# A change to a kernel

A Trainium2 kernel in raw Bass. Each change is traced through the code before it is run; then its result is given, and at the end why.

## The inputs

From the reference program:

~~~python
D_MODEL = 1024
BATCH = 1
SEQ = 256
DEPTH = 4
CHUNK = 64
QBLOCK = 128
ROPE_THETA = 10000.0
NORM_EPS = 1e-6
N_MIXERS = 3
A_HEADS = 8
A_QK_DIM = 64
A_V_DIM = 2 * A_QK_DIM
A_WIDTH = A_HEADS * A_V_DIM
A_QK_WIDTH = A_HEADS * 2 * A_QK_DIM
A_IN = 2 * A_QK_WIDTH + A_WIDTH + A_WIDTH
B_WIDTH = D_MODEL
B_CONV = 31
B_IN = 3 * B_WIDTH
C_HEADS = 8
C_NOPE = 128
C_ROPE = 64
C_QK = C_NOPE + C_ROPE
C_V = 128
C_Q_LORA = 256
C_KV_LORA = 128
C_WIDTH = C_HEADS * C_V
C_IN = C_Q_LORA + C_KV_LORA + C_ROPE + C_WIDTH
N_A = (DEPTH + 2) // 3
N_B = (DEPTH + 1) // 3
N_C = DEPTH // 3
DEPTH_2 = 2
N_EVEN = (DEPTH_2 + 1) // 2
N_ODD = DEPTH_2 // 2
N_Q_HEADS = 8
N_KV_HEADS = 2
HEAD_DIM = 64
Q_GROUP = N_Q_HEADS // N_KV_HEADS
WINDOW = 128
ATTN_BLOCK = 128
ALIBI_MAX = 8.0
CONV_WIDTH_B = D_MODEL // 2
CONV_GROUPS_B = 8
CONV_K_B = 3
Q_DIM = N_Q_HEADS * HEAD_DIM
KV_DIM = N_KV_HEADS * HEAD_DIM
EVEN_IN = Q_DIM + 2 * KV_DIM + 3 * CONV_WIDTH_B
EVEN_MIX = Q_DIM + CONV_WIDTH_B
def setup_inputs(seed=0):
    out = dict(first_inputs(seed))
    for name, value in second_inputs(seed + 1).items():
        if name != "x":
            out[name + "_2"] = value
    return out
def setup_inputs(seed=0):
    import zlib
    import numpy as np
    out = dict(_drawn_inputs(seed))
    spreads = {}
    factors = {'a_norm_g': 3.728,
     'a_q_norm_g': 4.632,
     'a_k_norm_g': 5.767,
     'a_sub_norm_g': 5.764,
     'b_norm_g': 5.924,
     'b_b_in': 8.0,
     'b_conv_b': 8.0,
     'b_ln_g': 8.0,
     'b_ln_b': 8.0,
     'c_norm_g': 5.523,
     'c_cq_norm_g': 8.0,
     'c_ckv_norm_g': 8.0,
     'c_q_norm_g': 8.0,
     'c_k_norm_g': 7.915,
     'norm_mix_2': 3.826,
     'norm_ffn_2': 21.504,
     'hy_q_gain_2': 64.0,
     'hy_k_gain_2': 64.0,
     'hy_sinks_2': 43.152,
     'rg_conv_b_2': 30.162,
     'rg_gate_a_b_2': 64.0,
     'rg_gate_x_b_2': 64.0}
    for name, (base, spread) in spreads.items():
        noise = np.random.default_rng([zlib.crc32(name.encode()), seed]).standard_normal(out[name].shape)
        drawn = base * np.exp(spread * noise) if base else spread * noise
        out[name] = __import__('jax').numpy.asarray(drawn.astype(out[name].dtype))
    for name, factor in factors.items():
        out[name] = (out[name] * factor).astype(out[name].dtype)
    return out
~~~

## The kernel

This version passes the check below. Parts that the changes do not touch are left out, as marked.

~~~python
from contextlib import ExitStack
import numpy as np
import concourse.bass as bass
from concourse import mybir
ALU = mybir.AluOpType
ACT = mybir.ActivationFunctionType
F32 = mybir.dt.float32
F32R = mybir.dt.float32r
I32 = mybir.dt.int32
U32 = mybir.dt.uint32
AX = mybir.AxisListType.X
P = 128
SEQ = 256
TILES = SEQ // P
D = 1024
KC = D // P
EPS = 1e-6
MASKED = -1e30
A_HEADS, A_QK, A_V = 8, 64, 128
A_LAMBDA_INIT = (0.8 - 0.6 * float(np.exp(-0.3 * 0)), 0.8 - 0.6 * float(np.exp(-0.3 * 3)))
CHUNK = 64
CONV_TAPS = 31
C_HEADS, C_NOPE, C_ROPE, C_V = 8, 128, 64, 128
# ... lines 24 to 26 left out
H_HEADS, H_KV_HEADS, H_DIM = 8, 2, 64
H_WINDOW = 128
H_CONV = 512
H_TAPS = 3
R_HEADS = 8
R_TAPS = 4
# ... lines 33 to 38 left out
RAW = 6
SPLIT = 3
# ... lines 41 to 73 left out
    half = A_QK // 2
# ... lines 75 to 98 left out
class Banks:
# ... lines 100 to 106 left out
    def plan(self, name, ring=0, parts=False):
        n = self.turns[ring]
        self.turns[ring] += 1
        self.at[name] = (ring + n % 4, n // 4)
        self.order[name] = len(self.order)
        if parts:
            self.in_parts[name] = len(self.in_parts)
    def again(self, name, before):
        bank, use = self.at[before]
        self.at[name] = (bank, use + 1)
class Steps:
    def __init__(self, eng, sem):
        self.eng, self.sem, self.done = eng, sem, 0
    def link(self, instruction):
        self.done = self.done + 1
        instruction.then_inc(self.sem, 1)
        self.eng.wait_ge(self.sem, self.done)
# ... lines 124 to 130 left out
        before = A_FIRST[n - 1]
# ... lines 132 to 155 left out
            order.append(("output", g))
    return order
def piece_name(layer, piece):
    kind, u, half, t = piece
    return (layer, kind, 2 * u + t)
# ... lines 161 to 173 stand in the diff
    return [
        ("low", 0), ("low", 1), gate(0, 0, 0), gate(0, 0, 1), ("lowturn", 0), ("lowturn", 1), gate(0, 1, 0),
        ("kv", 0), ("kv", 1), ("q", 0), ("q", 1), gate(0, 1, 1), ("kv", 2), ("kv", 3), ("kturn", 0), ("kturn", 1),
        ("q", 2), ("q", 3), gate(1, 0, 0), ("qturn", 0), ("qturn", 1), ("kv", 4), ("kv", 5), ("kturn", 2), ("kturn", 3),
        gate(1, 0, 1), ("kv", 6), ("kv", 7), ("qturn", 2), ("qturn", 3), ("q", 4), ("q", 5), ("kturn", 4), ("kturn", 5),
# ... lines 179 to 240 left out
    first, last = [("gates", h) for h in range(4)], [("gates", h) for h in range(4, R_HEADS)]
# ... lines 242 to 258 left out
    last = FF_STEPS - 1
# ... lines 260 to 284 left out
def plan_banks():
    banks = Banks()
# ... lines 287 to 290 left out
        for kind, i in a_attention_order():
# ... lines 292 to 304 left out
        for kind, i in h_order() + h_attention_order():
# ... lines 306 to 325 left out
    def c_all(layer):
        for kind, i in c_order() + c_attention_order():
# ... lines 328 to 336 left out
            elif kind == "values":
                if i % GROUP == 0:
                    banks.plan((layer, "values", i // GROUP), Banks.LONG)
            else:
                banks.plan((layer, kind, i), parts=kind in ("lowturn", "output"))
    def out(layer):
        for i in range(4):
            banks.plan((layer, "out", i), Banks.LONG)
            if layer in RAW_NORM and i == 1:
                for part in range(2):
                    banks.plan(("norm", RAW_NORM[layer], part), parts=True)
    def in_order(layer, order):
        for kind, i in order:
            banks.plan((layer, kind, i), Banks.LONG if kind == "turn" else Banks.SHORT)
    norm(0)
    in_order("a0", a_order())
    a_attention("a0")
    norm(1)
    for kind, i in b_order():
# ... lines 356 to 361 stand in the diff
    norm(3)
    in_order("a1", a_order())
    a_attention("a1")
    norm(4)
    h_all("h")
    norm(5)
    for kind, j, t in ffn_order():
        if kind != "down":
            banks.plan(("ffn", kind, j, t), parts=kind == "turn")
    out("ffn")
    norm(6)
    for kind, i in r_order():
        banks.plan(("r", kind, i), Banks.LONG if kind == "y" else Banks.SHORT)
    for i in range(4):
        banks.plan(("r", "out", i), Banks.LONG)
# ... lines 377 to 385 left out
    for kind, j in moe_order():
        if kind != "index" and kind not in DOWN:
            banks.plan(("moe", kind, j), parts=kind in ("gather", "turn"))
    for half in range(2):
# ... lines 390 to 397 left out
    def __init__(self, src, shape, last, step, plain=False):
        self.src, self.shape, self.last, self.step, self.plain = src, shape, last, step, plain
# ... lines 400 to 403 left out
def plan_granules(w, banks):
    granules, first = [], {}
    halves = 0
# ... lines 407 to 417 left out
        last = (layer, kind, 2 * u + 1) if half == 1 else halves
        granules.append(Granule(rows(a, 4 * half, 4 * half + 4, col, 512), (4, 512), last, banks.ticks[(layer, kind, u, half)] - 1))
    def in_pieces(a, layer, kind, u):
        for half in range(2):
            in_piece(a, layer, kind, u, half, 512 * u)
    def whole(a, col, n, last, plain=False):
        granules.append(Granule(rows(a, 0, a.shape[0] // P, col, n), (a.shape[0] // P, n), last, banks.order[last], plain))
# ... lines 425 to 427 left out
    for layer in ("a0", "b", "c", "a1", "h", "ffn", "r"):
        first[layer] = len(granules)
        if layer[0] == "a":
            j = int(layer[1])
            for u in A_FIRST:
                halved(w["a_w_in"][j], 512 * u, 512, [(layer, "product", 2 * u), (layer, "product", 2 * u + 1)])
            for u in A_BESIDE:
                in_pieces(w["a_w_in"][j], layer, "product", u)
            for n in range(2):
# ... lines 437 to 443 stand in the diff
            halved(a, 0, C_HEAD_IN, [(layer, "low", 0), (layer, "low", 1)])
            for half in range(2):
                in_piece(a, layer, "gate", 0, half, C_HEAD_IN)
            whole(w["c_w_uq"][0], 0, 4 * C_QK, (layer, "q", 3))
            whole(w["c_w_ukv"][0], 0, C_HEADS * (C_NOPE + C_V), (layer, "kv", 7))
            in_piece(a, layer, "gate", 1, 0, C_HEAD_IN + 512)
            whole(w["c_w_uq"][0], 4 * C_QK, 4 * C_QK, (layer, "q", 7))
# ... lines 451 to 500 left out
    for before, granule in zip(granules, granules[1:]):
# ... lines 502 to 509 left out
    def rearrange(self, pattern, **sizes):
        return Parts(self.high.rearrange(pattern, **sizes), self.low.rearrange(pattern, **sizes))
class Buffers:
    pass
class Core:
    def __init__(self, nc, ctx, w, consts, const_at, out, banks, plan):
        self.nc, self.w, self.consts, self.out = nc, w, consts, out
        self.banks = banks
        self.granules, self.first_granule, self.halves = plan
# ... lines 519 to 522 left out
        def sem(name):
            return ctx.enter_context(nc.semaphore(name))
        self.psum = ctx.enter_context(nc.psum_tensor("psum", [P, 8, 512], F32))
        self.raw = sb("raw", [P, RAW, GRANULE])
# ... lines 527 to 530 left out
        self.hT = Parts(sb("hT_high", [P, KC, SEQ], F32R), sb("hT_low", [P, KC, SEQ], F32R))
# ... lines 532 to 547 left out
        self.ident, self.before, self.ones, self.mean = const("ident"), const("before"), const("ones"), const("mean")
# ... lines 549 to 581 left out
        self.first = small(TILES * 2)
        self.gap, self.both = small(TILES), small(TILES)
        self.share = small(TILES * 2)
        self.chosen = small(TILES * N_EXPERTS).rearrange("p (t e) -> p t e", t=TILES)
        self.weight = small(TILES * N_EXPERTS).rearrange("p (t e) -> p t e", t=TILES)
# ... lines 587 to 599 left out
        self.landed = [sem(f"granule_landed_{i}") for i in range(RAW)]
# ... lines 601 to 640 left out
        self.h_gated = sem("h_gated")
        self.h_high_ready = sem("h_high_ready")
        self.h_mixed = sem("h_mixed")
        self.b_gate_ready = sem("b_gate_ready")
        self.b_pair_done = sem("b_pair_done")
# ... lines 646 to 651 stand in the diff
        self.b_diagonals = sem("b_diagonals")
        self.b_gated = sem("b_gated")
        self.b_high_ready = sem("b_high_ready")
        self.b_mixed = sem("b_mixed")
        self.h_q_staged = sem("h_q_staged")
# ... lines 657 to 683 left out
    def carve(self, *shape):
        n = int(np.prod(shape))
        a = self.arena[:, self.carved:self.carved + n]
        self.carved += n
        assert self.carved <= ARENA
        if len(shape) == 2:
            return a.rearrange("p (a b) -> p a b", a=shape[0])
        if len(shape) == 3:
            return a.rearrange("p (a b c) -> p a b c", a=shape[0], b=shape[1])
        return a
    def bank(self, name):
        return self.psum[:, self.banks.at[name][0], :]
    def take(self, pe, name, more=0):
        b, use = self.banks.at[name]
        if use > 0:
            pe.wait_ge(self.freed[b], use + more)
    def fill(self, matmul, name):
        matmul.then_inc(self.filled[self.banks.at[name][0]], 1)
    def wait_filled(self, eng, name, more=0):
        b, use = self.banks.at[name]
        eng.wait_ge(self.filled[b], use + 1 + more)
    def release(self, instruction, name):
        instruction.then_inc(self.freed[self.banks.at[name][0]], 1)
    def wait_released(self, eng, name, more=0):
        b, use = self.banks.at[name]
        eng.wait_ge(self.freed[b], use + 1 + more)
    def wait_part(self, eng, name, more=0):
        eng.wait_ge(self.part_ready, self.banks.in_parts[name] + 1 + more)
    def wait_landed(self, eng, g):
        eng.wait_ge(self.landed[g % RAW], 16 * (g // RAW + 1))
# ... lines 714 to 718 left out
    def column(self, name, c, row=0):
        r = VECTOR_ROWS[name][0] + row
        return self.vecs[:, c, r:r + 1]
# ... lines 722 to 731 left out
def sync_weights(k, sp):
# ... lines 733 to 735 left out
    for g, granule in enumerate(k.granules):
# ... lines 737 to 748 left out
        sp.dma_start(k.raw[:, g % RAW, 0:c * n], k.w["weights"][g][:, 0:c * n]).then_inc(k.landed[g % RAW], 16)
def ahead(k, eng, name, limit=None):
    engine = "act" if eng is k.nc.scalar else "dve"
    step = name if isinstance(name, int) else k.banks.order[name]
    while k.split_so_far[engine] < len(k.granules):
        g = k.split_so_far[engine]
        granule = k.granules[g]
        if not granule.plain:
            n = granule.number
            if n >= SPLIT and split_granules(k)[n - SPLIT].step >= step:
                return
            if g >= RAW and k.granules[g - RAW].plain and k.granules[g - RAW].step >= step:
                return
            if engine == "act":
                if n >= SPLIT:
                    k.wait_used(eng, split_granules(k)[n - SPLIT].last)
                k.wait_landed(eng, g)
            split(k, eng, n % SPLIT, g % RAW, granule.shape[0] * granule.shape[1], granule.number)
            if limit is not None:
                limit -= 1
                if limit == 0:
                    k.split_so_far[engine] += 1
                    return
        k.split_so_far[engine] += 1
def split_granules(k):
    return [granule for granule in k.granules if not granule.plain]
def split(k, eng, slot, raw_slot, n, number):
    high, low, raw = k.high[:, slot, 0:n], k.low[:, slot, 0:n], k.raw[:, raw_slot, 0:n]
    if eng is k.nc.scalar:
        eng.activation(high, raw, ACT.Copy).then_inc(k.high_ready, 1)
    else:
        eng.wait_ge(k.high_ready, number + 1)
        eng.tensor_tensor(low, raw, high.bitcast(F32), ALU.subtract).then_inc(k.low_ready, 1)
def split_first_piece(k, eng, g):
# ... lines 783 to 785 left out
    for c in range(4):
        high, low, raw = (a[:, g, n * c:n * (c + 1)] for a in (k.high, k.low, k.raw))
        if eng is k.nc.scalar:
            eng.activation(high, raw, ACT.Copy).then_inc(k.first_high if c < 3 else k.high_ready, 1)
        else:
# ... lines 791 to 794 left out
            eng.tensor_tensor(low, raw, high.bitcast(F32), ALU.subtract).then_inc(k.first_low if c < 3 else k.low_ready, 1)
# ... lines 796 to 808 left out
def one_pass(pe, out, lhs, rhs, start, stop):
    chunks = lhs.shape[1]
    for c in range(chunks):
        last = pe.matmul(out, lhs[:, c, :], rhs[:, c, :], start=start and c == 0, stop=stop and c == chunks - 1)
# ... lines 813 to 819 left out
def rope_tables(k, v, steps, tables, gain, tile_tables=True):
    half = A_QK // 2
# ... lines 822 to 827 left out
    steps = k.engine_steps["dve"]
# ... lines 829 to 884 left out
        last = act.activation(k.h[:, t, 512 * half:512 * (half + 1)], k.x[:, t, 512 * half:512 * (half + 1)], ACT.Square,
                              scale=float(D) ** -0.5, accum_out=k.half_ms[:, place:place + 1])
# ... lines 887 to 889 left out
    layer = [name for name in RAW_NORM if RAW_NORM[name] == n][0]
# ... lines 891 to 902 left out
def first_rows_squares(k, act, layer):
    for i in (0, 2):
        k.wait_released(act, (layer, "out", i))
    act.activation(k.h[:, 0, :], k.x[:, 0, :], ACT.Square, scale=float(D) ** -0.5, accum_out=k.ms[:, 0:1]).then_inc(k.tile_squares, 1)
def last_rows_squares(k, v, half):
    cols = slice(512 * half, 512 * (half + 1))
# ... lines 909 to 914 left out
        if k.banks.order[name] not in k.added:
# ... lines 916 to 921 left out
def tiled_scalar(k, act, n, x_from):
    at, layer = tiled_at(n), x_from[0][0]
# ... lines 924 to 933 left out
    for half in range(2):
        cols = slice(512 * half, 512 * (half + 1))
        act.activation(k.h[:, 1, cols], k.x[:, 1, cols], ACT.Copy, scale=k.rstd[:, 1:2]).then_inc(k.tile_scaled, 1)
def tiled_vector(k, v, n, x_from):
    layer = x_from[0][0]
# ... lines 939 to 945 left out
    at, steps = tiled_at(n), k.engine_steps["pool"]
# ... lines 947 to 971 left out
def norm_scalar(k, act, n, x_from):
# ... lines 973 to 980 left out
    if n == 0:
        act.wait_ge(k.x_landed[0], 16)
        act.activation(k.h[:, 0, :], k.x[:, 0, :], ACT.Square, scale=float(D) ** -0.5, accum_out=k.ms[:, 0:1]).then_inc(k.ms_ready, 1)
# ... lines 984 to 1056 left out
        steps = k.engine_steps["pool"]
# ... lines 1058 to 1064 left out
def inverse_root(k, pool, ms, rstd, ready, eps=EPS):
    n = ms.shape[1]
    k.engine_steps["pool"].link(pool.tensor_scalar(rstd, ms, eps, None, ALU.add))
    pool.tensor_tensor(rstd, rstd, k.neghalf[:, 0:n], ALU.pow).then_inc(ready, 1)
# ... lines 1069 to 1086 left out
def wait_normed(k, pe, parts):
    n, done = k.normed
    for i in range(done, parts):
        k.wait_released(pe, ("norm", n, i))
    k.normed = (n, max(done, parts))
def wait_high_normed(k, pe, parts):
    n, done = k.high_normed
# ... lines 1094 to 1096 left out
def products(k, pe, names, g, lhs, kc, n, first=0, halves=2, ready=None, turn=None):
    chunks = kc // halves
    columns = slice(first, first + n)
    for half in range(halves):
# ... lines 1101 to 1104 left out
        for t, name in enumerate(names):
# ... lines 1106 to 1109 left out
            for c in range(chunks):
                at = half * chunks + c
                if ready is not None and c % 2 == 0:
                    pe.wait_ge(ready[0], unit + c // 2 + 1)
# ... lines 1114 to 1128 left out
            for c in range(chunks):
                at = half * chunks + c
                if ready is not None and c % 2 == 0:
                    pe.wait_ge(ready[1], unit + c // 2 + 1)
# ... lines 1133 to 1146 left out
    for half in range(2):
        last = channel_half(k, pe, name, g, half)
# ... lines 1149 to 1159 left out
        last = pe.matmul(out, w.high[:, c, :], k.hT.low[:, c, :], start=False, stop=(c == KC - 1))
    return last
def out_tensor(k, pe, layer, ready=None):
# ... lines 1163 to 1170 left out
        if layer in RAW_NORM and i == 1:
# ... lines 1172 to 1177 left out
        if layer in RAW_NORM and n == 0:
# ... lines 1179 to 1205 left out
    b.gate = k.carve(TILES, A_HEADS * A_V)
    b.raw = k.h[:, 0, 0:512]
# ... lines 1208 to 1213 left out
    b.y, b.squares = b.q, b.squares2[:, 0, :]
    return b
def q_root(k, t, head, m, n=1):
    first = 8 * (2 * (head // 4) + t) + 2 * (head % 4) + m
# ... lines 1218 to 1222 left out
    kind, u, half, t = piece
# ... lines 1224 to 1238 left out
    last = one_pass(pe, k.bank(name), lhs.low, w.high, False, half == 1)
# ... lines 1240 to 1244 left out
    b, layer = a_buffers(k, j), f"a{j}"
    staged0 = STAGED[layer][1]
    n = 0
    for kind, i in a_order():
# ... lines 1249 to 1263 left out
def a_attention_tensor(k, pe, j, b):
    layer = f"a{j}"
# ... lines 1266 to 1268 left out
    for step, i in a_attention_order():
# ... lines 1270 to 1290 left out
        if step == "values":
            t, head = item(i)
            name = (layer, step, i // GROUP)
            if i % GROUP == 0:
                k.take(pe, name)
                k.wait_released(pe, (layer, "product", 8 + 2 * (head // 4) + t))
# ... lines 1297 to 1311 left out
    b, layer = a_buffers(k, j), f"a{j}"
    for kind, i in a_order():
        name = (layer, kind, i)
        bank = k.bank(name)
# ... lines 1316 to 1353 left out
def a_attention_scalar(k, act, j, b):
    layer = f"a{j}"
    probs, weights, turned = attention_buffers(k)
    base = ITEMS * ATTENTIONS[layer]
    for s in range(ITEMS + 5):
        for i in A_EVICT.get(s, ()):
            a_evict(k, act, layer, b, i)
        if s < ITEMS:
# ... lines 1362 to 1368 left out
            for m in range(2):
                last = act.activation(probs[:, s % 2, SEQ * m:SEQ * m + e], k.bank(name)[:, SEQ * m:SEQ * m + e], ACT.Exp,
                                      bias=low[:, m:m + 1], scale=q_root(k, t, head, m), accum_out=sums[m])
# ... lines 1372 to 1389 left out
        if s >= 8 and (s - 8) % GROUP == 0:
# ... lines 1391 to 1393 left out
            act.activation(k.yT.high[:, GROUP * half:GROUP * (half + 1), P * t:P * (t + 1)], src, ACT.Copy,
                           scale=k.column("a_sub_norm_g", 0, j)).then_inc(k.part_ready, 1)
# ... lines 1396 to 1398 left out
def a_attention_vector(k, v, j, b):
    layer = f"a{j}"
    steps = k.engine_steps["dve"]
    probs, weights, turned = attention_buffers(k)
    base = ITEMS * ATTENTIONS[layer]
    for s in range(ITEMS + 5):
# ... lines 1405 to 1426 left out
        if s >= 7 and (s - 7) % GROUP == 0 and g < 4:
# ... lines 1428 to 1430 left out
            k.wait_released(v, (layer, "product", 12 + 2 * half + t))
# ... lines 1432 to 1435 left out
            for h in range(GROUP):
                place, cols = GROUP * (g % 2) + h, slice(A_V * h, A_V * (h + 1))
# ... lines 1438 to 1443 left out
            v.wait_ge(steps.sem, steps.done)
            k.wait_released(v, name)
            v.sem_inc(k.staged, 1)
# ... lines 1447 to 1449 left out
        if s >= 8 and (s - 8) % GROUP == 0:
# ... lines 1451 to 1453 left out
            chunks, tile = slice(GROUP * half, GROUP * (half + 1)), slice(P * t, P * (t + 1))
# ... lines 1455 to 1463 left out
    b, layer = a_buffers(k, j), f"a{j}"
    steps = k.engine_steps["dve"]
# ... lines 1466 to 1500 left out
def rotate_raw(k, v, steps, squares, cos, sin, b, out, name):
    half = A_QK // 2
    def grouped(a):
        return a.rearrange("p (g d) -> p g d", g=8)
    raw, direct, swapped = grouped(k.bank(name)), grouped(b.direct), grouped(b.swapped)
    v.wait_ge(k.group_squares, squares)
    v.tensor_tensor(direct, raw, over_groups(cos, 8), ALU.mult).then_inc(steps.sem, 1)
    v.tensor_tensor(swapped[:, :, 0:half], raw[:, :, half:], over_groups(sin[:, 0:half], 8), ALU.mult).then_inc(steps.sem, 1)
    steps.done += 2
    k.release(v.tensor_tensor(swapped[:, :, half:], raw[:, :, 0:half], over_groups(sin[:, half:], 8), ALU.mult), name)
    v.wait_ge(steps.sem, steps.done)
    k.wait_released(v, name)
    v.tensor_tensor(grouped(out), direct, swapped, ALU.add).then_inc(k.staged, 1)
def rotate(k, v, steps, bank, rstd, groups, cos, sin, b, out, name):
    half = A_QK // 2
# ... lines 1516 to 1518 left out
    raw, direct, swapped = grouped(b.raw), grouped(b.direct), grouped(b.swapped)
# ... lines 1520 to 1526 left out
def a_pool(k, pool, j):
    b, layer = a_buffers(k, j), f"a{j}"
# ... lines 1529 to 1533 left out
    steps = k.engine_steps["pool"]
    for i in range(8):
        n = GROUP_MS[layer] + i
        pool.wait_ge(k.group_ms_ready, n + 1)
        cols = slice(8 * (i % 4), 8 * (i % 4 + 1))
        if i < 4:
            eps = k.half_eps[:, 2 + i % 2:3 + i % 2]
            inverse_root(k, pool, k.group_ms[:, cols], k.q_root[:, cols], k.group_rstd_ready, eps)
        else:
            eps = k.half_eps[:, i % 2:i % 2 + 1]
            inverse_root(k, pool, k.group_ms[:, cols], k.group_rstd[:, cols], k.group_rstd_ready, eps)
    eps = EPS / (1.0 - A_LAMBDA_INIT[j]) ** 2
    for g in range(4):
        cols = slice(GROUP * (g % 2), GROUP * (g % 2 + 1))
        sums, out_eps, rstd = k.first_sums[:, cols], k.out_eps[:, cols], k.out_rstd[:, cols]
# ... lines 1549 to 1551 left out
        steps.link(pool.tensor_tensor(rstd, out_eps, k.out_ms[:, cols], ALU.add))
        pool.tensor_tensor(rstd, rstd, k.neghalf[:, 0:GROUP], ALU.pow).then_inc(k.out_rstd_ready, 1)
def b_buffers(k):
    k.reset_arena()
    b = Buffers()
# ... lines 1557 to 1564 stand in the diff
    spare, rest = k.carve(n), k.h[:, :, :].rearrange("p t d -> p (t d)")
    b.rstd = rest[:, 0:SEQ]
    b.diagonals = [a.rearrange("p (c k q) -> p c k q", c=2, k=TENSOR_TAPS) for a in (spare, rest[:, SEQ:SEQ + n])]
    return b
def b_pool(k, pool):
    b = b_buffers(k)
    k.wait_filled(pool, ("norm", 1, 3))
    for pair in range(4):
        if pair >= 2:
            k.wait_filled(pool, ("b", "taps", pair - 2))
        for half in range(2):
            for tap in range(TENSOR_TAPS):
# ... lines 1577 to 1596 stand in the diff
            k.take(pe, name)
            for half in range(2):
                for tap in range(TENSOR_TAPS):
# ... lines 1600 to 1611 stand in the diff
    t, pair = B_UNITS[n]
# ... lines 1613 to 1623 stand in the diff
        for half in range(2):
            c, cols = 2 * pair + half, slice(SEQ * half, SEQ * (half + 1))
# ... lines 1626 to 1631 stand in the diff
        act.activation(b.squares[:, c, :], b.conv[:, c, :], ACT.Square).then_inc(k.b_squares_ready, 1)
    name = ("b", "squares")
    k.wait_filled(act, name)
    for t in range(TILES):
        tile = slice(P * t, P * (t + 1))
        act.activation(b.root[:, tile], k.bank(name)[:, tile], ACT.Sqrt, bias=k.b_eps).then_inc(k.b_root_ready, 1)
    act.wait_ge(k.b_root_ready, TILES)
    act.sem_inc(k.freed[k.banks.at[name][0]], 1)
    for n in range(len(B_UNITS) + 1):
        if n < len(B_UNITS):
            t, pair = B_UNITS[n]
            tile = slice(P * t, P * (t + 1))
            act.wait_ge(k.b_normed, n + 1)
            for c in (2 * pair, 2 * pair + 1):
                last = act.activation(b.squares[:, c, tile], b.conv[:, c, tile], ACT.Silu, scale=k.column("b_ln_g", c), bias=k.column("b_ln_b", c))
            last.then_inc(k.b_silu_ready, 1)
        if n >= 1:
# ... lines 1649 to 1654 stand in the diff
    steps = k.engine_steps["dve"]
# ... lines 1656 to 1661 stand in the diff
        k.wait_released(v, b_name)
        for half in range(2):
            c = 2 * pair + half
            cols = slice(SEQ * half, SEQ * (half + 1))
            last = v.scalar_tensor_tensor(b.padded[:, c, pad:], k.bank(a_name)[:, cols], k.column("b_b_in", c, 0),
                                          b.gate_in[:, pair % 2, cols], ALU.add, ALU.mult)
# ... lines 1668 to 1688 stand in the diff
            c = 2 * pair + half
            v.wait_ge(steps.sem, steps.done - 1 + half)
            last = v.tensor_tensor(b.conv[:, c, :], b.conv[:, c, :], k.bank(name)[:, SEQ * half:SEQ * (half + 1)], ALU.add)
# ... lines 1692 to 1698 stand in the diff
        taps(pair)
    ahead(k, v, ("b", "squares"))
    k.wait_filled(v, ("b", "sum"))
    for c in range(KC):
        v.tensor_tensor(b.conv[:, c, :], b.conv[:, c, :], k.bank(("b", "sum"))[:, 0:SEQ], ALU.subtract).then_inc(k.b_mean_gone, 1)
    v.wait_ge(k.b_mean_gone, KC)
    v.sem_inc(k.freed[k.banks.at[("b", "sum")][0]], 1)
    def root(t):
        tile = slice(P * t, P * (t + 1))
        v.wait_ge(k.b_root_ready, t + 1)
        steps.link(v.reciprocal(b.rstd[:, tile], b.root[:, tile]))
    def normed(n):
        part, t = unit_of(n), B_UNITS[n][0]
        v.tensor_tensor(b.conv[part], b.conv[part], over_groups(b.rstd[:, P * t:P * (t + 1)], 2), ALU.mult).then_inc(k.b_normed, 1)
    def gated(n):
        part = unit_of(n)
        v.wait_ge(k.b_silu_ready, n + 1)
        v.tensor_tensor(b.squares[part], b.squares[part], b.gate[part], ALU.mult).then_inc(k.b_gated, 1)
    def low(n):
        part = unit_of(n)
        v.wait_ge(k.b_high_ready, n + 1)
        v.tensor_tensor(k.yT.low[part], b.squares[part], k.yT.high[part].bitcast(F32), ALU.subtract).then_inc(k.b_mixed, 1)
# ... lines 1721 to 1739 left out
    b.gate = k.carve(TILES, C_WIDTH)
# ... lines 1741 to 1743 left out
    b.squares = k.carve(2, 512)
# ... lines 1745 to 1756 left out
    kind, u, half, t = piece
# ... lines 1758 to 1775 left out
    last = one_pass(pe, k.bank(name), lhs.low, w.high, False, half == 1)
# ... lines 1777 to 1783 left out
    for kind, i in c_order():
# ... lines 1785 to 1788 left out
        bank = k.bank(name)
# ... lines 1790 to 1862 left out
def c_scalar(k, act):
# ... lines 1864 to 1866 left out
    for kind, i in c_order():
# ... lines 1868 to 1877 left out
        bank = k.bank(name)
# ... lines 1879 to 1890 left out
        if kind in ("q", "kv"):
            if n >= 4:
                act.wait_ge(k.group_ms_ready, GROUP_MS["c"] + n - 1)
            squares = b.squares[:, n % 2, :]
# ... lines 1895 to 1930 left out
def c_attention_scalar(k, act, b):
    base = ITEMS * ATTENTIONS["c"]
    for s in range(C_STEPS):
        if s < ITEMS:
# ... lines 1935 to 1942 left out
            act.sem_inc(k.freed[k.banks.at[name][0]], 1)
# ... lines 1944 to 1957 left out
def c_vector(k, v):
    b = c_buffers(k)
    steps = k.engine_steps["dve"]
# ... lines 1961 to 1967 left out
        first = 8 * ((base + n) % 4)
        return k.group_rstd[:, first:first + m]
    def reduce(n):
        kind, i = turns[n]
        ahead(k, v, ("c", kind, i))
        v.wait_ge(k.c_squares, n - 1)
        col, squares = 8 * ((base + n) % 4), b.squares[:, n % 2, :]
        last = v.tensor_reduce(k.group_ms[:, col:col + 2], squares[:, 0:2 * C_NOPE].rearrange("p (h n) -> p h n", h=2), AX, ALU.add)
# ... lines 1976 to 1979 left out
    def consume_low(n):
        _, i = turns[n]
        name = ("c", "low", i)
        bank, low, root = k.bank(name), b.low[:, i, :], roots(n, 3)
# ... lines 1984 to 1990 left out
        v.sem_inc(k.c_low_staged, 1)
    def low_turned(i):
        name = ("c", "lowturn", i)
        bank, tile = k.bank(name), slice(P * i, P * (i + 1))
# ... lines 1995 to 2000 left out
    def consume_q(n):
# ... lines 2002 to 2004 left out
        half = C_ROPE // 2
        cos, sin = b.q_tables[:, 2 * t, :], b.q_tables[:, 2 * t + 1, :]
        direct, swapped, summed = (a.rearrange("p (h n) -> p h n", h=2) for a in (b.direct, b.swapped, b.summed))
        raw = q[:, 2 * P:3 * P].rearrange("p (h n) -> p h n", h=2)
        k.wait_released(v, name)
        v.wait_ge(k.group_rstd_ready, base + n + 1)
        v.tensor_tensor(direct, raw, over_groups(cos, 2), ALU.mult).then_inc(steps.sem, 1)
        v.tensor_tensor(swapped[:, :, 0:half], raw[:, :, half:], over_groups(sin[:, 0:half], 2), ALU.mult).then_inc(steps.sem, 1)
        v.tensor_tensor(swapped[:, :, half:], raw[:, :, 0:half], over_groups(sin[:, half:], 2), ALU.mult).then_inc(steps.sem, 1)
# ... lines 2014 to 2017 left out
        v.wait_ge(steps.sem, steps.done)
# ... lines 2019 to 2045 left out
def c_attention_vector(k, v, b):
    steps = k.engine_steps["dve"]
    base, scale = ITEMS * ATTENTIONS["c"], SCORE_SCALE["c"]
    for s in range(C_STEPS):
# ... lines 2050 to 2059 left out
        if s >= C_Y_STEP and (s - C_Y_STEP) % GROUP == 0 and g < 4:
# ... lines 2061 to 2070 left out
            for h in range(GROUP):
                cols = slice(C_V * h, C_V * (h + 1))
# ... lines 2073 to 2076 left out
            v.sem_inc(k.staged, 1)
        g = (s - C_OUTPUT_STEP - 1) // GROUP
        if s >= C_OUTPUT_STEP + 1 and (s - C_OUTPUT_STEP - 1) % GROUP == 0:
# ... lines 2080 to 2082 left out
            chunks, tile = slice(GROUP * half, GROUP * (half + 1)), slice(P * t, P * (t + 1))
# ... lines 2084 to 2094 left out
def rope_one(k, v, steps, bank, root, cos, sin, b, out):
    half = C_ROPE // 2
# ... lines 2097 to 2101 left out
    v.wait_ge(steps.sem, steps.done)
# ... lines 2103 to 2105 left out
    for kind, i in c_order():
        if kind in ("low", "q", "kv"):
# ... lines 2108 to 2121 left out
    b.squares = k.carve(2, 512)
# ... lines 2123 to 2125 left out
    b.padded = k.carve(4, H_TAPS - 1 + SEQ)
    b.conv = k.carve(4, SEQ)
    b.raw = k.carve(512)
# ... lines 2129 to 2138 left out
    last = channel_half(k, pe, name, g, half)
# ... lines 2140 to 2142 left out
    u, half, t = piece
# ... lines 2144 to 2161 left out
    last = one_pass(pe, k.bank(name), lhs.low, w.high, False, half == 0)
# ... lines 2163 to 2166 left out
def h_tensor(k, pe):
    b = h_buffers(k)
    g = k.first_granule["h"]
    for kind, i in h_order():
        name = ("h", kind, i)
        if kind in ("q", "kv"):
# ... lines 2173 to 2186 left out
    for step, i in h_attention_order():
# ... lines 2188 to 2206 left out
        if step == "values":
# ... lines 2208 to 2214 left out
            place, cols = H_DIM * (i % GROUP), slice(H_DIM * (head // 4), H_DIM * (head // 4 + 1))
# ... lines 2216 to 2235 left out
    for kind, i in h_order():
# ... lines 2237 to 2241 left out
        bank = k.bank(name)
# ... lines 2243 to 2245 left out
        if kind in ("q", "kv"):
# ... lines 2247 to 2292 left out
def h_vector(k, v):
    b = h_buffers(k)
    steps = k.engine_steps["dve"]
    pad = H_TAPS - 1
# ... lines 2297 to 2301 left out
        kind, i = turns[n]
# ... lines 2303 to 2307 left out
    def consume(n):
        kind, i = turns[n]
        name = ("h", kind, i)
        groups, gain = h_groups(kind)
        bank = k.bank(name)
# ... lines 2313 to 2315 left out
        raw = b.raw[:, at:at + groups * H_DIM].rearrange("p (g d) -> p g d", g=groups)
# ... lines 2317 to 2327 left out
    def convolve(i):
# ... lines 2329 to 2334 left out
        for tap in range(H_TAPS):
            for c in (2 * i, 2 * i + 1):
                window, weight = b.padded[:, c, tap:tap + SEQ], k.column("hy_conv_w_2", c, tap)
# ... lines 2338 to 2341 left out
    def gate(i):
        name, mixed = ("h", "gate", i), b.conv[:, 2 * i:2 * i + 2, :]
        k.wait_filled(v, name)
        k.release(v.tensor_tensor(mixed, k.bank(name).rearrange("p (c t) -> p c t", c=2), mixed, ALU.mult), name)
        k.wait_released(v, name)
        v.sem_inc(k.h_gated, 1)
    def mixed_low(i):
        v.wait_ge(k.h_high_ready, i + 1)
        chunks = slice(4 + 2 * i, 6 + 2 * i)
# ... lines 2351 to 2362 left out
    for s in range(H_STEPS):
# ... lines 2364 to 2392 left out
        if s >= H_OUTPUT_STEP + 1 and (s - H_OUTPUT_STEP - 1) % GROUP == 0:
            t, half, name = g // 2, g % 2, ("h", "output", g)
            k.wait_part(v, name)
            chunks, tile = slice(2 * half, 2 * half + 2), slice(P * t, P * (t + 1))
# ... lines 2397 to 2434 left out
    for kind, j, t in ffn_order():
        name = ("ffn", kind, j, t)
        if kind in ("gate", "up") and t == 0:
# ... lines 2438 to 2483 left out
    for kind, j, t in ffn_order():
# ... lines 2485 to 2499 left out
    for kind, j, t in ffn_order():
# ... lines 2501 to 2518 left out
    b.padded = k.carve(KC, R_TAPS - 1 + SEQ)
    b.conv = k.carve(KC, SEQ)
    b.keep = k.carve(KC, SEQ)
    b.take = k.carve(KC, SEQ)
# ... lines 2523 to 2529 left out
    for kind, i in r_order():
        name = ("r", kind, i)
        if kind in ("x", "y"):
# ... lines 2533 to 2544 left out
    for at, (half, n) in enumerate(((0, 0), (0, 1), (1, 0), (1, 1))):
# ... lines 2546 to 2605 left out
        for pair in pairs:
# ... lines 2607 to 2612 left out
        for pair in pairs:
# ... lines 2614 to 2620 left out
def r_vector(k, v):
# ... lines 2622 to 2625 left out
    steps = k.engine_steps["dve"]
    pad = R_TAPS - 1
    v.tensor_scalar(k.negdecay, k.decay, -1.0, None, ALU.mult).then_inc(k.r_decay_ready, 1)
    steps.link(v.memset(b.padded[:, :, 0:pad], 0.0))
    def conv(pair):
        ahead(k, v, ("r", "x", pair))
        k.wait_released(v, ("r", "x", pair))
        for tap in range(R_TAPS):
            for c in (2 * pair, 2 * pair + 1):
                window, weight = b.padded[:, c, tap:tap + SEQ], k.column("rg_conv_w_2", c, tap)
# ... lines 2636 to 2728 left out
def round_granules():
    order, granules, halves = moe_order(), [], 0
# ... lines 2731 to 2859 left out
def scatter_tensor(k, pe, b, i, t):
# ... lines 2861 to 2866 left out
    cols = slice(512 * half, 512 * (half + 1))
# ... lines 2868 to 2979 left out
def moe_scalar(k, act):
# ... lines 2981 to 2986 left out
    def one_round(t, by_rows):
        more = short_turns(t)
        done = SPLIT
        for index, (kind, i) in enumerate(moe_order()):
            name = ("moe", kind, i)
            if (kind, i) != ("turn", FF_STEPS - 1):
                done = split_round(k, act, done, index, t)
# ... lines 2994 to 3011 left out
        for half in range(2):
            name = ("moe", "expert", half)
            cols = slice(512 * half, 512 * (half + 1))
# ... lines 3015 to 3030 left out
def moe_vector(k, v):
# ... lines 3032 to 3062 left out
    def put(expert, second):
        for tile in range(TILES):
            column = k.place[:, second, tile, expert:expert + 1] if isinstance(expert, int) else \
# ... lines 3066 to 3092 left out
    def weigh(expert):
        column = k.weight[:, :, expert:expert + 1] if isinstance(expert, int) else k.weight[:, :, bass.ds(expert, 1)]
# ... lines 3095 to 3251 left out
WEIGHTS = ("a_w_in", "a_w_out", "b_w_in", "b_w_out", "c_w_in", "c_w_uq", "c_w_ukv", "c_w_out", "hy_w_in_2", "hy_w_out_2",
# ... lines 3253 to 3269 left out
def kernel(**inputs):
# ... lines 3271 to 3292 left out
    w["base"] = nc.dram_tensor("base", (SEQ + SLOTS, D), F32, kind="Internal").ap()
# ... lines 3294 to 3298 left out
~~~

## The check

Each version is built for the chip and then run in the instruction-level simulator with its race detector on. The run must end, and the outputs must be finite and agree with the reference within bounds. A version can fail by a data race, a semaphore race, a deadlock, NaN or inf, wrong values, a read of memory that it has not written, or a refusal by the build. The simulator fills memory that was never written with NaN and refuses most reads of bytes that still belong to an earlier tile.

## Change 1, to the kernel above

~~~diff
--- before.py
+++ after.py
@@ -161,13 +161,15 @@
 B_PRODUCTS = [(kind, pair) for pair in range(4) for kind in (1, 0)] + [(2, pair) for pair in range(4)]
 TENSOR_TAPS = 7
 NEXT_GATE = 25
+LEAD = 16
 def b_order():
     order = []
-    for i in range(len(B_PRODUCTS)):
+    for i in range(len(B_PRODUCTS) - 1):
         order.append(("product", i))
         if i % 2 == 1 and 3 <= i < 10:
             order.append(("taps", i // 2 - 1))
     return order
+LAST_PRODUCT = ("b", "product", len(B_PRODUCTS) - 1)
 def c_order():
     def gate(u, half, t):
         return ("piece", ("gate", u, half, t))
@@ -356,6 +358,7 @@
         banks.plan(("b", kind, i), Banks.LONG if kind == "taps" else Banks.SHORT)
     banks.plan(("b", "sum"), Banks.LONG)
     banks.plan(("b", "squares"), Banks.LONG)
+    banks.plan(LAST_PRODUCT)
     out("b")
     norm(2)
     c_all("c")
@@ -437,7 +440,7 @@
                 in_pieces(w["a_w_out"][j], layer, "out", n)
         if layer == "b":
             for i, (kind, pair) in enumerate(B_PRODUCTS):
-                whole(w["b_w_in"][0], D * kind + 2 * P * pair, 2 * P, (layer, "product", i), plain=True)
+                whole(w["b_w_in"][0], D * kind + 2 * P * pair, 2 * P, (layer, "product", max(i, 1)), plain=True)
             out(layer, w["b_w_out"][0])
         if layer == "c":
             a = w["c_w_in"][0]
@@ -646,6 +649,7 @@
         self.conv_ready = sem("conv_ready")
         self.b_mean_gone = sem("b_mean_gone")
         self.b_squares_ready = sem("b_squares_ready")
+        self.b_first_gate = sem("b_first_gate")
         self.b_root_ready = sem("b_root_ready")
         self.b_normed = sem("b_normed")
         self.b_silu_ready = sem("b_silu_ready")
@@ -1557,8 +1561,8 @@
     b.padded = k.carve(KC, CONV_TAPS - 1 + SEQ)
     b.conv = k.carve(KC, SEQ)
     b.gate = k.carve(KC, SEQ)
-    b.squares = k.carve(KC, SEQ)
-    b.hT = b.squares
+    b.hT = k.carve(KC, SEQ)
+    b.squares = b.padded[:, :, 0:SEQ]
     b.gate_in = k.carve(2, 2 * SEQ)
     b.root = k.carve(SEQ)
     n = 2 * TENSOR_TAPS * P
@@ -1577,20 +1581,38 @@
                 last = pool.tensor_scalar(b.diagonals[pair % 2][:, half, tap, :], k.ident, k.column("b_conv_w", 2 * pair + half, tap),
                                           None, ALU.mult)
         last.then_inc(k.b_diagonals, 1)
+def b_begin(k, pe, i):
+    k.wait_landed(pe, k.first_granule["b"] + i)
+    k.take(pe, ("b", "product", i))
+def b_product(k, pe, b, i, half, chunks):
+    return b_chunk(k, pe, b, i, half, k.bank(("b", "product", i))[:, SEQ * half:SEQ * (half + 1)], chunks)
+def b_chunk(k, pe, b, i, half, out, chunks):
+    w = k.raw[:, (k.first_granule["b"] + i) % RAW, :].rearrange("p (c n) -> p c n", c=KC)
+    for c in chunks:
+        wait_normed(k, pe, c // 2 + 1)
+        last = pe.matmul(out, w[:, c, P * half:P * (half + 1)], b.hT[:, c, :], start=(c == 0), stop=(c == KC - 1))
+    return last
+def first_products(k, pe, b):
+    for half in range(2):
+        name = ("b", "product", half)
+        k.take(pe, name)
+        for i in range(2):
+            if half == 0:
+                k.wait_landed(pe, k.first_granule["b"] + i)
+            last = b_chunk(k, pe, b, i, half, k.bank(name)[:, SEQ * i:SEQ * (i + 1)], range(KC))
+        k.fill(last, name)
 def b_tensor(k, pe):
     b = b_buffers(k)
     for kind, i in b_order():
         name = ("b", kind, i)
         if kind == "product":
-            g = k.first_granule["b"] + i
-            k.wait_landed(pe, g)
-            k.take(pe, name)
-            w = k.raw[:, g % RAW, :].rearrange("p (c n) -> p c n", c=KC)
-            for half in range(2):
-                for c in range(KC):
-                    wait_normed(k, pe, c // 2 + 1)
-                    last = pe.matmul(k.bank(name)[:, SEQ * half:SEQ * (half + 1)], w[:, c, P * half:P * (half + 1)], b.hT[:, c, :],
-                                     start=(c == 0), stop=(c == KC - 1))
+            if i == 0:
+                first_products(k, pe, b)
+            if i < 2:
+                continue
+            b_begin(k, pe, i)
+            b_product(k, pe, b, i, 0, range(KC))
+            last = b_product(k, pe, b, i, 1, range(KC))
         else:
             pe.wait_ge(k.b_diagonals, i + 1)
             pe.wait_ge(k.b_pair_done, i + 1)
@@ -1600,12 +1622,21 @@
                     last = pe.matmul(k.bank(name)[:, SEQ * half:SEQ * (half + 1)], b.diagonals[i % 2][:, half, tap, :],
                                      b.padded[:, 2 * i + half, tap:tap + SEQ], start=(tap == 0), stop=(tap == TENSOR_TAPS - 1))
         k.fill(last, name)
-    for name, what, ready in (("sum", b.conv, k.conv_ready), ("squares", b.squares, k.b_squares_ready)):
-        k.take(pe, ("b", name))
-        for c in range(KC):
-            pe.wait_ge(ready, c + 1)
-            last = pe.matmul(k.bank(("b", name))[:, 0:SEQ], k.mean, what[:, c, :], start=(c == 0), stop=(c == KC - 1))
-        k.fill(last, ("b", name))
+    k.take(pe, ("b", "sum"))
+    for c in range(KC):
+        pe.wait_ge(k.conv_ready, c + 1)
+        last = pe.matmul(k.bank(("b", "sum"))[:, 0:SEQ], k.mean, b.conv[:, c, :], start=(c == 0), stop=(c == KC - 1))
+    k.fill(last, ("b", "sum"))
+    i = LAST_PRODUCT[2]
+    b_begin(k, pe, i)
+    b_product(k, pe, b, i, 0, range(4))
+    k.take(pe, ("b", "squares"))
+    for c in range(KC):
+        pe.wait_ge(k.b_squares_ready, c + 1)
+        last = pe.matmul(k.bank(("b", "squares"))[:, 0:SEQ], k.mean, b.squares[:, c, :], start=(c == 0), stop=(c == KC - 1))
+    k.fill(last, ("b", "squares"))
+    b_product(k, pe, b, i, 0, range(4, KC))
+    k.fill(b_product(k, pe, b, i, 1, range(KC)), LAST_PRODUCT)
     out_tensor(k, pe, "b", (k.b_high_ready, k.b_mixed))
 B_UNITS = [(t, pair) for first in (0, 2) for t in range(TILES) for pair in (first, first + 1)]
 def unit_of(n):
@@ -1613,11 +1644,9 @@
     return slice(None), slice(2 * pair, 2 * pair + 2), slice(P * t, P * (t + 1))
 def b_scalar(k, act):
     b = b_buffers(k)
-    for i, (kind, pair) in enumerate(B_PRODUCTS):
-        if kind == 0:
-            continue
+    def gate_product(i):
+        kind, pair = B_PRODUCTS[i]
         name = ("b", "product", i)
-        ahead(k, act, name)
         k.wait_filled(act, name)
         if kind == 1 and pair >= 2:
             act.wait_ge(k.b_pair_done, pair - 1)
@@ -1626,6 +1655,15 @@
             dst = b.gate_in[:, pair % 2, cols] if kind == 1 else b.gate[:, c, :]
             last = act.activation(dst, k.bank(name)[:, cols], ACT.Sigmoid if kind == 1 else ACT.Silu, bias=k.column("b_b_in", c, kind))
         k.release(last, name)
+    for half in range(2):
+        ahead(k, act, ("b", "product", half))
+        k.wait_filled(act, ("b", "product", half))
+        act.activation(b.gate_in[:, 0, SEQ * half:SEQ * (half + 1)], k.bank(("b", "product", half))[:, 0:SEQ], ACT.Sigmoid,
+                       bias=k.column("b_b_in", half, 1)).then_inc(k.b_first_gate, 1)
+    for i in range(2, len(B_PRODUCTS) - 1):
+        if B_PRODUCTS[i][0] != 0:
+            ahead(k, act, ("b", "product", i))
+            gate_product(i)
     ahead(k, act, ("b", "squares"))
     for c in range(KC):
         act.wait_ge(k.b_mean_gone, c + 1)
@@ -1649,6 +1687,8 @@
             part = unit_of(n - 1)
             act.wait_ge(k.b_gated, n)
             act.activation(k.yT.high[part], b.squares[part], ACT.Copy).then_inc(k.b_high_ready, 1)
+        if n == 3:
+            gate_product(LAST_PRODUCT[2])
     out_scalar(k, act, "b")
 def b_vector(k, v):
     b = b_buffers(k)
@@ -1656,6 +1696,15 @@
     pad = CONV_TAPS - 1
     steps.link(v.memset(b.padded[:, :, 0:pad], 0.0))
     steps.link(v.memset(k.b_eps, EPS))
+    def first_gate(half):
+        name, cols = ("b", "product", half), slice(SEQ * half, SEQ * (half + 1))
+        k.wait_filled(v, name)
+        v.wait_ge(k.b_first_gate, half + 1)
+        k.release(v.scalar_tensor_tensor(b.padded[:, half, pad:], k.bank(name)[:, SEQ:2 * SEQ], k.column("b_b_in", half, 0),
+                                         b.gate_in[:, 0, cols], ALU.add, ALU.mult), name)
+        k.wait_released(v, name)
+        if half == 1:
+            v.sem_inc(k.b_pair_done, 1)
     def gate(pair):
         b_name, a_name = ("b", "product", 2 * pair), ("b", "product", 2 * pair + 1)
         k.wait_filled(v, a_name)
@@ -1668,21 +1717,47 @@
         k.release(last, a_name)
         k.wait_released(v, a_name)
         v.sem_inc(k.b_pair_done, 1)
-    def taps(pair):
-        for tap in range(TENSOR_TAPS, CONV_TAPS):
-            if tap == NEXT_GATE and pair < 3:
-                gate(pair + 1)
+    def tap_of(c, tap, out, begin):
+        window, weight = b.padded[:, c, tap:tap + SEQ], k.column("b_conv_w", c, tap)
+        if begin and tap == TENSOR_TAPS:
+            last = v.tensor_scalar(out, window, weight, k.column("b_conv_b", c), ALU.mult, ALU.add)
+        elif begin:
+            last = v.tensor_scalar(out, window, weight, None, ALU.mult)
+        else:
+            last = v.scalar_tensor_tensor(out, window, weight, out, ALU.mult, ALU.add)
+        last.then_inc(steps.sem, 1)
+        steps.done += 1
+    def two_sums(c, first, beyond, spare):
+        for tap in range(first, beyond):
+            if tap > first + 1 or first > TENSOR_TAPS:
+                v.wait_ge(steps.sem, steps.done - 1)
+            odd = (tap - first) % 2 == 1
+            tap_of(c, tap, spare if odd else b.conv[:, c, :], tap == TENSOR_TAPS or tap == first + 1)
+        v.wait_ge(steps.sem, steps.done)
+        steps.link(v.tensor_tensor(b.conv[:, c, :], b.conv[:, c, :], spare, ALU.add))
+    def first_taps():
+        first_gate(0)
+        two_sums(0, TENSOR_TAPS, TENSOR_TAPS + LEAD, b.conv[:, KC - 1, :])
+        first_gate(1)
+        for tap in range(TENSOR_TAPS, CONV_TAPS - LEAD):
             for half in range(2):
-                c = 2 * pair + half
-                window, weight = b.padded[:, c, tap:tap + SEQ], k.column("b_conv_w", c, tap)
                 if tap > TENSOR_TAPS:
                     v.wait_ge(steps.sem, steps.done - 1)
-                if tap == TENSOR_TAPS:
-                    last = v.tensor_scalar(b.conv[:, c, :], window, weight, k.column("b_conv_b", c), ALU.mult, ALU.add)
-                else:
-                    last = v.scalar_tensor_tensor(b.conv[:, c, :], window, weight, b.conv[:, c, :], ALU.mult, ALU.add)
-                last.then_inc(steps.sem, 1)
-                steps.done += 1
+                tap_of(half, tap + LEAD * (1 - half), b.conv[:, half, :], half == 1 and tap == TENSOR_TAPS)
+        gate(1)
+        v.wait_ge(steps.sem, steps.done)
+        two_sums(1, CONV_TAPS - LEAD, CONV_TAPS, b.conv[:, KC - 2, :])
+    def taps(pair):
+        if pair == 0:
+            first_taps()
+        else:
+            for tap in range(TENSOR_TAPS, CONV_TAPS):
+                if tap == NEXT_GATE and pair < 3:
+                    gate(pair + 1)
+                for half in range(2):
+                    if tap > TENSOR_TAPS:
+                        v.wait_ge(steps.sem, steps.done - 1)
+                    tap_of(2 * pair + half, tap, b.conv[:, 2 * pair + half, :], tap == TENSOR_TAPS)
         name = ("b", "taps", pair)
         k.wait_filled(v, name)
         for half in range(2):
@@ -1692,7 +1767,6 @@
             last.then_inc(k.conv_ready, 1)
         v.wait_ge(k.conv_ready, 2 * pair + 2)
         v.sem_inc(k.freed[k.banks.at[name][0]], 1)
-    gate(0)
     for pair in range(4):
         if pair == 3:
             ahead(k, v, ("b", "sum"))
~~~

### Trace

1. The hunks, in order.
- `LEAD = 16`. `b_order` now yields products 0 to 10, and `LAST_PRODUCT` is ("b","product",11).
- `plan_banks` plans `LAST_PRODUCT` on the default ring, after "sum" and "squares".
- The granules of products 0 and 1 both name product 1 as their last use.
- A new semaphore `b_first_gate` is added.
- `b.hT` gets the carve that `b.squares` had. `b.squares` becomes columns 0:256 of `b.padded`.
- PE gains `first_products`, `b_begin` and `b_chunk`, and the last product is wrapped around "squares".
- ACT gains a separate first gate, and product 11 is evicted at `n == 3`.
- DVE gains `first_gate`, `tap_of`, `two_sums` and `first_taps`. The opening `gate(0)` is removed.

2. Arena. The carve order was padded, conv, gate, squares (KC x SEQ). It is now padded, conv, gate, hT (KC x SEQ), so total and offsets are unchanged. `b.squares` takes no new space. Chunk c occupies columns 0:256 of a 286-column row, and no index into it exceeds SEQ. `unit_of` yields three slices, which suit the sliced view.

3. Does ACT write `b.squares` while someone still reads `b.padded`? The writer is `act.activation(b.squares[:, c, :], ...Square)` after `act.wait_ge(k.b_mean_gone, c + 1)`. The readers are the DVE taps and the PE taps matmuls. DVE increments `b_mean_gone` only after `k.wait_filled(v, ("b", "sum"))`. PE fills sum after `conv_ready` 8, and each `conv_ready` increment follows `k.wait_filled(v, name)` of its taps bank. All 31 taps of every chunk are therefore finished. That wait chain closes the alias.

4. Can the last product read a spoiled `b.hT`? Only the old alias wrote squares there. Now Square, Silu and the gating all go to padded, so hT survives until product 11. Where the norm writes b.hT is left out; it finds the buffer under the name `hT`, still defined.

5. Banks. Default ring 0 carries products 0 to 10 and then 11, the same twelve turns as before. "squares" keeps the LONG ring. PE takes 11 before "squares" although it is planned after. Both orderings are harmless if the rings are disjoint, and `plan` gives `(ring + n % 4, n // 4)` per ring; `Banks.SHORT` and `Banks.LONG` themselves are left out. Product 11 waits for the release of product 7, which `gate(3)` makes inside `taps(2)`.

6. First products by hand. For half 0, take bank of product 0, then i=0 fills columns 0:256 with the gate rows after waiting for granule 0, and i=1 fills 256:512 with the a rows after waiting for granule 1. Each group has start at c=0. The second start clears the bank's written bits, but the first group is complete by then. The Trainium skill's PSUM page says only bits are cleared, so its data stays. Half 1 does the same in product 1's bank. `if i < 2: continue` skips the outer `k.fill`, giving one fill per bank.

7. Do ACT and DVE collide in these banks? ACT reads columns 0:256 and increments `b_first_gate`. DVE does `v.wait_ge(k.b_first_gate, half + 1)` before its read at 256:512, and alone releases. PE cannot reuse the bank before both reads end. The Trainium skill's PSUM page counts two readers of one bank as a collision, and this wait separates them. Biases are row 1 for the gate and row 0 for a, as `gate_product` and `gate` use them.

8. `gate_in` reuse. Product 4 (kind 1, pair 2) overwrites gate_in[0] after `b_pair_done` >= 1. `first_gate(1)` issues that increment after `k.wait_released`, and half 0 was waited for in `first_gate(0)`. Increments number one from `first_gate`, then `gate(1)`, `gate(2)`, `gate(3)`: four, matching PE's `i + 1` up to 4.

9. DVE, chunk 0. `two_sums(0, 7, 23, conv[7])`: tap 7 writes conv[0] with bias; tap 8 writes the spare by multiplication alone. Tap 9 waits done-1, which is tap 7; tap 10 waits for tap 8. Tap 22 goes to the spare. Then a full wait and a linked add follow. Next, `range(7, 15)`: half 0 takes taps 23 to 30 and half 1 takes 7 to 14. At tap 8, half 0 waits done-1, its previous update. Chunk 0 gets exactly 7..30.

10. DVE, chunk 1. After `gate(1)` and a full wait, `two_sums(1, 15, 31, conv[6])` runs. Tap 15 is even-numbered from first and `begin` is false, so it accumulates into conv[1]. Tap 16 begins the spare by plain multiplication, since it is not 7. Tap 17 waits for tap 15. Taps 15 to 30 complete 7..30 and the bias is added once. Spares conv[6] and conv[7] are rewritten by pair 3's tap 7 with a begin, after the linked adds, so no stale sum remains.

11. For pair 0, is the later add after `wait_ge(steps.sem, steps.done - 1 + half)` still ordered? The last step was a link, already waited. For pairs 1 to 3 the sequence is the old one, including `gate(pair + 1)` at tap 25.

12. PE tail. Product 11 half 0 runs chunks 0..3, then eight matmuls go to the squares bank, then chunks 4..7 without start. The interruption is in another bank, so bits and partial sum stay. Half 1 starts only when half 0 is complete. ACT reads after the single fill.

13. Could ACT at `n == 3` wait for ever? It needs product 11 filled. PE fills it after squares, whose inputs ACT produced before the Sqrt. Nothing on PE between them waits for ACT's later work. `out_tensor` comes afterwards.

14. Who first reads gate chunks 6 and 7? B_UNITS[5] is (0,3), so `gated(5)` waits `b_silu_ready` >= 6. Silu 5 is issued two iterations after the gate eviction. The Trainium skill calls ACT's queue strict FIFO; in-order completion is what `last.then_inc` on a pair relies on too. The eviction is ahead of Silu 4 and 5 on that queue. No separate wait on the eviction exists, so this is the thinnest ordering.

15. Weights. Granule 0 is read for both banks; its reuse by granule 6 now waits on product 1, the later fill, so half 1's reads are protected. Granule 11's slot goes to the sixth granule after it, and its step is product 11's order. In `ahead` for ("b","squares"), `split_granules(k)[n - SPLIT].step >= step` returns before that granule is reached, so ACT does not wait for a landing behind product 11. Granules 0 and 1 now share one step; the loop over neighbouring granules is left out, so whether equality is accepted cannot be shown.

16. Weighing: taps, banks, counts and aliases all close. The riskiest new access is the squares write over `b.padded`, closed by `act.wait_ge(k.b_mean_gone, c + 1)`. Residual doubt lies in the late gate eviction and the left-out granule loop. The forecast is that the version should pass.

Verdict before the run: it passes the check (chance of passing: 86 in 100).

### Result

The version passed the check. It also gave the right result on a Trainium2 chip.

## Why change 1 passed

A near version failed with a data race:

~~~text
PsumBankConflict: PSUM bank conflict (core 0): Activation READ(psum) and the earlier PE WRITE(psum) both use PSUM bank 0, partitions 0-31, and nothing orders them: the earlier instruction is PE instruction #674 and engine Activation is only synchronized with PE instructions through #664.
Prior Instruction I-1974 :  PE Matmult out=[dt.float32@psum_set+256:[[4096, 128], [1, 256]]] in=[dt.float32@arena_set+6640:[[12320, 128], [1, 256]], dt.float32@raw_set+4480:[[12288, 128], [1, 128]]] start_tensor_calc=False stop_tensor_calc=False tile_size=(128, 128) tile_position=(0, 0) 
[cut]
~~~

From that version to this one:

~~~diff
--- before.py
+++ after.py
@@ -441,5 +441,5 @@
         if layer == "b":
             for i, (kind, pair) in enumerate(B_PRODUCTS):
-                whole(w["b_w_in"][0], D * kind + 2 * P * pair, 2 * P, (layer, "product", i), plain=True)
+                whole(w["b_w_in"][0], D * kind + 2 * P * pair, 2 * P, (layer, "product", max(i, 1)), plain=True)
             out(layer, w["b_w_out"][0])
         if layer == "c":
@@ -650,5 +650,4 @@
         self.b_mean_gone = sem("b_mean_gone")
         self.b_squares_ready = sem("b_squares_ready")
-        self.b_first_half = sem("b_first_half")
         self.b_first_gate = sem("b_first_gate")
         self.b_root_ready = sem("b_root_ready")
@@ -1587,16 +1586,20 @@
     k.take(pe, ("b", "product", i))
 def b_product(k, pe, b, i, half, chunks):
+    return b_chunk(k, pe, b, i, half, k.bank(("b", "product", i))[:, SEQ * half:SEQ * (half + 1)], chunks)
+def b_chunk(k, pe, b, i, half, out, chunks):
     w = k.raw[:, (k.first_granule["b"] + i) % RAW, :].rearrange("p (c n) -> p c n", c=KC)
     for c in chunks:
         wait_normed(k, pe, c // 2 + 1)
-        last = pe.matmul(k.bank(("b", "product", i))[:, SEQ * half:SEQ * (half + 1)], w[:, c, P * half:P * (half + 1)], b.hT[:, c, :],
-                         start=(c == 0), stop=(c == KC - 1))
+        last = pe.matmul(out, w[:, c, P * half:P * (half + 1)], b.hT[:, c, :], start=(c == 0), stop=(c == KC - 1))
     return last
 def first_products(k, pe, b):
-    for i in range(2):
-        b_begin(k, pe, i)
-        b_product(k, pe, b, i, 0, range(KC)).then_inc(k.b_first_half, 1)
-    for i in range(2):
-        k.fill(b_product(k, pe, b, i, 1, range(KC)), ("b", "product", i))
+    for half in range(2):
+        name = ("b", "product", half)
+        k.take(pe, name)
+        for i in range(2):
+            if half == 0:
+                k.wait_landed(pe, k.first_granule["b"] + i)
+            last = b_chunk(k, pe, b, i, half, k.bank(name)[:, SEQ * i:SEQ * (i + 1)], range(KC))
+        k.fill(last, name)
 def b_tensor(k, pe):
     b = b_buffers(k)
@@ -1645,8 +1648,5 @@
         kind, pair = B_PRODUCTS[i]
         name = ("b", "product", i)
-        if i == 0:
-            act.wait_ge(k.b_first_half, 1)
-        else:
-            k.wait_filled(act, name)
+        k.wait_filled(act, name)
         if kind == 1 and pair >= 2:
             act.wait_ge(k.b_pair_done, pair - 1)
@@ -1654,11 +1654,12 @@
             c, cols = 2 * pair + half, slice(SEQ * half, SEQ * (half + 1))
             dst = b.gate_in[:, pair % 2, cols] if kind == 1 else b.gate[:, c, :]
-            if i == 0 and half == 1:
-                k.wait_filled(act, name)
             last = act.activation(dst, k.bank(name)[:, cols], ACT.Sigmoid if kind == 1 else ACT.Silu, bias=k.column("b_b_in", c, kind))
-            if i == 0 and half == 0:
-                last.then_inc(k.b_first_gate, 1)
         k.release(last, name)
-    for i in range(len(B_PRODUCTS) - 1):
+    for half in range(2):
+        ahead(k, act, ("b", "product", half))
+        k.wait_filled(act, ("b", "product", half))
+        act.activation(b.gate_in[:, 0, SEQ * half:SEQ * (half + 1)], k.bank(("b", "product", half))[:, 0:SEQ], ACT.Sigmoid,
+                       bias=k.column("b_b_in", half, 1)).then_inc(k.b_first_gate, 1)
+    for i in range(2, len(B_PRODUCTS) - 1):
         if B_PRODUCTS[i][0] != 0:
             ahead(k, act, ("b", "product", i))
@@ -1696,20 +1697,22 @@
     steps.link(v.memset(b.padded[:, :, 0:pad], 0.0))
     steps.link(v.memset(k.b_eps, EPS))
-    def gate(pair, halves=(0, 1)):
+    def first_gate(half):
+        name, cols = ("b", "product", half), slice(SEQ * half, SEQ * (half + 1))
+        k.wait_filled(v, name)
+        v.wait_ge(k.b_first_gate, half + 1)
+        k.release(v.scalar_tensor_tensor(b.padded[:, half, pad:], k.bank(name)[:, SEQ:2 * SEQ], k.column("b_b_in", half, 0),
+                                         b.gate_in[:, 0, cols], ALU.add, ALU.mult), name)
+        k.wait_released(v, name)
+        if half == 1:
+            v.sem_inc(k.b_pair_done, 1)
+    def gate(pair):
         b_name, a_name = ("b", "product", 2 * pair), ("b", "product", 2 * pair + 1)
-        if halves == (0,):
-            v.wait_ge(k.b_first_half, 2)
-            v.wait_ge(k.b_first_gate, 1)
-        else:
-            k.wait_filled(v, a_name)
-            k.wait_released(v, b_name)
-        for half in halves:
+        k.wait_filled(v, a_name)
+        k.wait_released(v, b_name)
+        for half in range(2):
             c = 2 * pair + half
             cols = slice(SEQ * half, SEQ * (half + 1))
             last = v.scalar_tensor_tensor(b.padded[:, c, pad:], k.bank(a_name)[:, cols], k.column("b_b_in", c, 0),
                                           b.gate_in[:, pair % 2, cols], ALU.add, ALU.mult)
-        if halves == (0,):
-            steps.link(last)
-            return
         k.release(last, a_name)
         k.wait_released(v, a_name)
@@ -1734,7 +1737,7 @@
         steps.link(v.tensor_tensor(b.conv[:, c, :], b.conv[:, c, :], spare, ALU.add))
     def first_taps():
-        gate(0, (0,))
+        first_gate(0)
         two_sums(0, TENSOR_TAPS, TENSOR_TAPS + LEAD, b.conv[:, KC - 1, :])
-        gate(0, (1,))
+        first_gate(1)
         for tap in range(TENSOR_TAPS, CONV_TAPS - LEAD):
             for half in range(2):
~~~

The easiest place to break was the early start on chunk 0: ACT and DVE must read the first half-result while PE is still computing the second. `first_products` gives each half its own bank: product 0's bank takes gate and a columns of half 0, product 1's bank those of half 1. `k.fill(last, name)` comes only after both groups of that bank, and `k.wait_filled(act, ("b", "product", half))` guards the reads.

The near version kept one product per bank. ACT read half 0 after `act.wait_ge(k.b_first_half, 1)` while PE went on to write half 1 of product 0 into the same bank. The message shows this: a PE write at `psum_set+256` in bank 0, `start_tensor_calc=False`, instruction #674, with ACT synchronized only through #664. The weight offset 4480 fits chunk 1, half 1 of raw slot 2, so product 0 is likely. Disjoint columns do not help. The deciding rule, in the message and in the Trainium skill's PSUM page, is that accesses by two engines to one bank and quadrant need an order.

Inside the shared bank, `v.wait_ge(k.b_first_gate, half + 1)` keeps DVE's read after ACT's, and DVE alone releases. Naming product 1 as granule 0's last use, `max(i, 1)`, keeps its weights until half 1 has used them.

The trace in hindsight. The forecast was right. Steps 6 and 7 decided it: one fill per bank after both groups, and `b_first_gate` between the ACT and DVE readers. Step 7 named reader against reader; it did not spell out the PE write against ACT read that the near version hit, though step 6's single fill covers it. Step 5 rested on the left-out ring constants, and step 15 left open whether equal steps are accepted; the build and run settle that they are. The late gate eviction of step 14 raised no fault in the run either.

To carry over. When a consumer is let in after the first half of a PSUM bank, check whether PE still writes the other half of that bank. If so, regroup the halves by bank, and recheck the order between the bank's readers and the last use of each weight granule.
